# A change to a kernel

A Trainium2 kernel in raw Bass. Each change is traced through the code before it is run; then its result is given, and at the end why.

## The inputs

From the reference program:

~~~python
D_MODEL = 1024
BATCH = 1
SEQ = 512
DEPTH = 2
N_MIXERS = 4
D_FF = 2816
NORM_EPS = 1e-6
N_SUBLAYERS = 3
N_ADA = 3 * N_SUBLAYERS
POOL_WINDOWS = (2, 4, 8, 16)
POOL_GROUP = D_MODEL // len(POOL_WINDOWS)
POOL_MAX_W = max(POOL_WINDOWS)
FOX_HEADS = 16
FOX_HEAD_DIM = D_MODEL // FOX_HEADS
FOX_BLOCK = 128
S5_GROUP = 16
S5_GROUPS = D_MODEL // S5_GROUP
S5_STATE = 64
S5_DT_MIN = 1e-3
S5_DT_MAX = 1e-1
CONV_WIDTH = 3
LAYERS_PER_MIXER = tuple(len(range(m, DEPTH, N_MIXERS)) for m in range(N_MIXERS))
N_BRANCH = 4
BRANCH_WIDTH = 256
MLA_HEADS = 4
MLA_Q_LORA = 384
MLA_KV_LORA = 128
MLA_NOPE = 64
MLA_ROPE = 32
MLA_V = 64
FNET_GROUPS = 4
FNET_GROUP_DIM = 64
DIFF_HEADS = 4
DIFF_HEAD_DIM = 32
HGRN_HEADS = 4
HGRN_KEY_DIM = 64
HGRN_VAL_DIM = 64
HGRN_CHUNK = 64
D_FF_2 = -(-8 * D_MODEL // (3 * 256)) * 256
ROPE_THETA = 10000.0
Q_BLOCK = 128
EPS = 1e-6
IN_TOTAL = sum(IN_WIDTHS)
_drawn_inputs = setup_inputs
def setup_inputs(seed=0):
    out = dict(first_inputs(seed))
    for name, value in second_inputs(seed + 1).items():
        if name != "x":
            out[name + "_2"] = value
    return out
def setup_inputs(seed=0):
    import zlib
    import numpy as np
    out = dict(_drawn_inputs(seed))
    spreads = {}
    factors = {'norm_g': 3.896,
     'pool_scale': 3.194,
     'fox_q_gain': 8.0,
     'fox_k_gain': 8.0,
     'ln_mix_2': 3.004,
     'mla_g_qa_2': 8.0,
     'mla_g_kva_2': 8.0,
     'mla_g_qn_2': 8.0,
     'mla_g_kn_2': 8.0,
     'diff_g_qn_2': 8.0,
     'diff_g_kn_2': 8.0,
     'diff_g_sub_2': 33.15,
     'hgrn_g_on_2': 30.564,
     'ln_ffn_2': 4.047,
     'diff_lk2_2': 3.165}
    for name, (base, spread) in spreads.items():
        noise = np.random.default_rng([zlib.crc32(name.encode()), seed]).standard_normal(out[name].shape)
        drawn = base * np.exp(spread * noise) if base else spread * noise
        out[name] = jnp.asarray(drawn.astype(out[name].dtype))
    for name, factor in factors.items():
        out[name] = (out[name] * factor).astype(out[name].dtype)
    return out
~~~

## The kernel

This version passes the check below. Parts that the changes do not touch are left out, as marked.

~~~python
from contextlib import ExitStack
import numpy as np
import concourse.bass as bass
from concourse import mybir
F32 = mybir.dt.float32
F32R = mybir.dt.float32r
BF16 = mybir.dt.bfloat16
U8 = mybir.dt.uint8
ALU = mybir.AluOpType
ACT = mybir.ActivationFunctionType
AX = mybir.AxisListType
P = 128
S = 512
D = 1024
DC = D // P
FF = 2816
FC = FF // P
TB = S // P
LAYERS = 2
EPS = 1e-6
STAGES = 4
WORDS = 8 * P
DOWN_K = [(0, 8), (8, 8), (16, 6)]
# ... lines 24 to 29 left out
    col, at = {}, 0
# ... lines 31 to 34 left out
        col[name] = at
# ... lines 36 to 43 left out
        self.unit = 0
        self.pair = 0
        self.xchunk = 0
# ... lines 47 to 50 left out
        self.item = 0
        self.block = 0
        self.head = 0
        self.opair = 0
        self.qk = 0
        self.turn = 0
        self.split_o = 0
        self.part = 0
# ... lines 59 to 62 left out
def build(nc, A, out):
    ctx = ExitStack()
    with ctx:
        def sem(name):
            return ctx.enter_context(nc.semaphore(name))
# ... lines 68 to 78 left out
        CH = S * 4
# ... lines 80 to 89 left out
        h_hi = at("h_hi", [P, DC * S], F32R, "h")
        h_lo = at("h_lo", [P, DC * S], F32R, "h", DC * CH)
# ... lines 92 to 103 left out
        sq = at("sq", [P, 2 * S], F32, "pairs", 4 * CH)
# ... lines 105 to 114 left out
        ident, ones, blk64, blk32, rot32, rot96, mask = (
            consts[:, CONST[c]:CONST[c] + P] for c in ("ident", "ones", "blk64", "blk32", "rot32", "rot96", "mask"))
        dft = consts[:, CONST["dft"]:CONST["dft"] + 2 * P]
        negident_r = small("negident_r", 16, F32R)
        ident_bf = small("ident_bf", P, BF16)
        mask_bf = small("mask_bf", P, BF16)
# ... lines 121 to 125 left out
        nmax = small("nmax", 16)
        rsum = small("rsum", 16)
        rinv = small("rinv", 16)
# ... lines 129 to 133 left out
        eps = small("eps", 1)
        bank = [ctx.enter_context(nc.psum_tensor(f"bank{i}", [P, S], F32)) for i in range(8)]
        GATE, UP, Y, STAT, MODS = bank[0:2], bank[2:4], bank[4:6], bank[6], bank[7]
# ... lines 137 to 142 left out
        unit_done = sem("unit_done")
# ... lines 144 to 147 left out
        x_written = sem("x_written")
# ... lines 149 to 168 left out
        z_ready = sem("z_ready")
# ... lines 170 to 175 left out
        gln_ready = sem("gln_ready")
        grstd_ready = sem("grstd_ready")
        gnormed = sem("gnormed")
        score_ready = sem("score_ready")
        nmax_ready = sem("nmax_ready")
        exp_ready = sem("exp_ready")
        p_scaled = sem("p_scaled")
        turned = sem("turned")
        pt_ready = [sem("pt_ready_even"), sem("pt_ready_odd")]
        head_done = sem("head_done")
        qk_hi_ready = sem("qk_hi_ready")
# ... lines 187 to 192 stand in the diff
        cum_ready = sem("cum_ready")
        part_done = sem("part_done")
# ... lines 195 to 220 left out
        def chunk(t, i, n=1):
            if isinstance(i, int):
                return t[:, i * S:(i + n) * S]
            return t[:, bass.ds(i * S, n * S)]
# ... lines 225 to 236 left out
        def rbuf(i, rows):
            return chunk((sg, prod)[i % 4 // 2], i % 2)[0:rows]
        def wk(i, m=1):
            return work[:, i * S:(i + m) * S]
        def rk(i):
# ... lines 242 to 255 stand in the diff
            return rk((FOX_QH if kind == "q" else FOX_KH) + c % 2)
        def fox_low(kind, c):
            return rk(FOX_AT[kind] + c % 2)
        fox_cum_parts = rk(FOX_CUM + 1)
        fox_cum_high = [(wk(FOX_CUM)[0:16], fox_cum_parts[r:r + 16]) for r in (0, 64)]
        fox_cum_low = [(wk(FOX_CUM)[0:16], fox_cum_parts[0:16], fox_cum_parts[r + 32:r + 48]) for r in (0, 64)]
        o_hi = at("o_hi", [P, 8 * S], F32R, "work", 28 * CH)
        o_lo = at("o_lo", [P, 8 * S], F32R, "work", 36 * CH)
# ... lines 264 to 269 left out
        def ex(i, m=1):
            return extra[:, i * S:(i + m) * S]
# ... lines 272 to 303 left out
        def diff_attention():
            def rows(m):
# ... lines 306 to 318 left out
        LEVELS = [256, 128, 64, 32, 16, 8, 4, 2, 1, 0]
# ... lines 320 to 323 left out
        def h_scores(hp, c):
            return ex(c) if hp == 0 else (ex(4), ex(5), wk(26), wk(27))[c]
        def fox_head(h):
            r = slice((h % 2) * 64, (h % 2) * 64 + 64)
            c = h // 2
# ... lines 329 to 336 stand in the diff
                return A["ffn_w_in"][l, s], A["ffn_w_out"][l, s]
            return A["w_gate_up_2"][i - 4], A["w_down_2"][i - 4]
# ... lines 339 to 346 left out
        def _(sp):
# ... lines 348 to 357 left out
            def ada_load(m, v, back=0):
# ... lines 359 to 365 left out
                rows = A["ada_w"][n.vec // 9, k * P:(k + 1) * P]
# ... lines 367 to 483 left out
                def link(ins):
                    chain[0] += 1
                    ins.then_inc(win_ready, 1)
                    pool.wait_ge(win_ready, chain[0])
# ... lines 488 to 506 left out
        def _(act):
            n = Tally()
            def convert(rel, i=0, per=STAGES):
# ... lines 510 to 513 left out
                act.wait_ge(w_loaded[slot], 16 * (u // STAGES + 1) + 16 * (per // STAGES) * i)
                if not (isinstance(i, int) and i == 0 and u < 2):
                    act.wait_ge(unit_done, per * i + u - 1)
                nc.scalar.activation(w_hi[:, w * WORDS:(w + 1) * WORDS], stage[:, slot * WORDS:(slot + 1) * WORDS],
                                     ACT.Copy).then_inc(w_hi_ready, 1)
            def squares(d, i=0, per=0):
# ... lines 520 to 525 stand in the diff
                nc.scalar.activation(chunk(sq, d % 2), chunk(x, d + per * i), ACT.Square).then_inc(sq_ready, 1)
            def norm():
                act.wait_ge(stat_ready, n.norm + 1)
                nc.scalar.activation(rstd[:], STAT[:], ACT.Ln, scale=1.0 / D, bias=eps[:, 0:1]).then_inc(ln_ready, 1)
                act.wait_ge(ln_ready, n.norm + 1)
                nc.scalar.activation(rstd[:], rstd[:], ACT.Exp, scale=-0.5).then_inc(rstd_ready, 1)
                n.norm += 1
            def normed(shift):
                for k in range(DC):
                    e = (n.norm - 1) * DC + k
                    act.wait_ge(t_ready, e + 1)
                    nc.scalar.activation(chunk(h_hi, k), chunk(sg, k % 2), ACT.Identity,
                                         bias=shift[:, k:k + 1]).then_inc(h_hi_ready, 1)
            def ffn(i):
# ... lines 540 to 556 left out
                def step_out(j):
                    for c in range(12):
                        last = j == 1 and c == 11
# ... lines 560 to 648 left out
            def output_product(count=DC):
                for d in range(count - 1):
                    convert(d + 2)
                    squares(d)
                squares(count - 1)
                convert(count + 1)
                n.unit += count
                n.xchunk += DC
            def pool_mixer():
                act.dma_start(wk(POOL_R, 4).rearrange("p (g t) -> p g t", g=4), A["window_rc"].partition_broadcast(P)) \
                    .then_inc(rc_loaded, 16)
                for k in range(DC):
                    e = (n.norm - 1) * DC + k
                    act.wait_ge(t_ready, e + 1)
                    nc.scalar.activation(wk(POOL_H + k), chunk(sg, k % 2), ACT.Identity,
                                         bias=shift_of(1)[:, k:k + 1]).then_inc(h_hi_ready, 1)
# ... lines 665 to 675 left out
                n.unit += 4
                n.xchunk += DC
# ... lines 678 to 734 stand in the diff
                nc.scalar.activation(prod[0:16, 0:S], prod[0:16, 0:S], ACT.Exp).then_inc(gate_steps, 1)
                act.wait_ge(gate_steps, 2)
                nc.scalar.activation(prod[0:16, 0:S], prod[0:16, 0:S], ACT.Ln, bias=ones[0:16, 0:1]) \
# ... lines 738 to 770 stand in the diff
                n.square += 2 * DC
                n.block += TB * 2 * DC
                n.turn += TB * 2 * DC
                n.head += 2 * DC
                n.opair += DC
                output_product()
            def parts(dsts):
                for dst in dsts:
                    rows, cols = dst.shape
                    act.wait_ge(part_done, n.part + 1)
                    nc.scalar.activation(dst, bank[n.z % 4][0:rows, 0:cols], ACT.Copy).then_inc(z_ready, 1)
                    n.part += 1
                    n.z += 1
            def splits(srcs, oc):
                for c, src in enumerate(srcs):
                    nc.scalar.activation(chunk(o_hi, oc + c), src, ACT.Copy).then_inc(split_hi, 1)
# ... lines 787 to 832 left out
            def mix(l):
# ... lines 834 to 855 left out
                small_norms(diff_sub_norms)
                act.wait_ge(gnormed, n.item)
# ... lines 858 to 863 stand in the diff
                recurrence(0)
                recurrence(1)
# ... lines 866 to 868 left out
                def step(j):
                    for nn in range(2):
                        for c, (kind, d) in enumerate(MERGE_UNITS):
                            rel = nn * 10 + c
# ... lines 873 to 922 left out
        def _(dve):
            n = Tally()
            chain = [0]
            def link(ins):
                chain[0] += 1
                ins.then_inc(dve_chain, 1)
                dve.wait_ge(dve_chain, chain[0])
# ... lines 930 to 997 left out
            def residual(d, y, i=0, per=0):
                cd = coef[:, d + per * i:d + per * i + 1]
                nc.vector.scalar_tensor_tensor(chunk(x, d + per * i), y, cd, chunk(x, d + per * i),
                                               ALU.mult, ALU.add).then_inc(x_written, 1)
            def ffn(i, s):
# ... lines 1003 to 1035 left out
                for j in range(2):
                    for c in range(12):
                        last = j == 1 and c == 11
                        if not last:
                            convert(c + 2, j, 12)
                        if c % 3 == 2:
                            dve.wait_ge(unit_done, n.unit + 12 * j + c + 1)
                            residual(c // 3, Y[(c // 3) % 2][:], j, 4)
                        if last:
                            convert(c + 2, j, 12)
                n.unit += 3 * DC
            def converts(count):
# ... lines 1048 to 1060 stand in the diff
                q = n.square
                rows = it["rows"]
                if q >= 2:
                    dve.wait_ge(gsum_done, q - 1)
                nc.vector.tensor_tensor(chunk(sq, q % 2)[0:rows], it["srcs"][a][0:rows], it["srcs"][a][0:rows],
                                        ALU.mult).then_inc(gsq_ready, 1)
# ... lines 1067 to 1083 left out
                            ins = nc.vector.scalar_tensor_tensor(dst[0:it["rows"]], src[0:it["rows"]],
                                                                 gn[0:it["rows"]], r, ALU.mult, ALU.mult)
# ... lines 1086 to 1093 left out
            def attention(at_):
                heads, causal = at_["heads"], at_["causal"]
                mp = len(heads[0]["maps"])
                def width(b):
                    return (b + 1) * P if causal else S
                def maxima(h):
                    for a in range(mp):
                        for b in range(TB):
                            e = n.block + (h * mp + a) * TB + b
                            col = (h % 2) * 8 + a * 4 + b
                            dve.wait_ge(score_ready, e + 1)
                            nc.vector.tensor_reduce(nmax[:, col:col + 1], bank[b][:, 0:width(b)], AX.X, ALU.max,
                                                    negate=True).then_inc(nmax_ready, 1)
# ... lines 1107 to 1196 left out
                    link(nc.vector.tensor_tensor(t, bank[4 + n.rot % 2][0:r["rows"], :], r["sin"], ALU.mult))
# ... lines 1198 to 1376 left out
            def fox(s):
                def low_weights(kind, c):
                    convert(fox_unit[kind, c] + 2)
                def squared(kind, c):
                    q = 2 * c + (kind == "k")
                    dve.wait_ge(z_ready, fox_unit[kind, c] + 1)
                    if q >= 2:
                        dve.wait_ge(gsum_done, q - 1)
                    src = fox_raw(kind, c)
                    nc.vector.tensor_tensor(chunk(sq, q % 2), src, src, ALU.mult).then_inc(gsq_ready, 1)
                def normed(kind, c):
                    item = 2 * c + (kind == "k")
                    dve.wait_ge(grstd_ready, item + 1)
                    gn = sgain[:, 0:1] if kind == "q" else vec[:, VEC["fox_k"]:VEC["fox_k"] + 1]
                    nc.vector.scalar_tensor_tensor(fox_raw(kind, c), fox_raw(kind, c), gn, rbuf(item, P), ALU.mult,
                                                   ALU.mult).then_inc(gnormed, 1)
                def low(src, hi, lo):
                    dve.wait_ge(qk_hi_ready, n.qk + 1)
                    nc.vector.tensor_tensor(lo, src, hi.bitcast(F32), ALU.subtract).then_inc(qk_ready, 1)
# ... lines 1396 to 1429 stand in the diff
                dve.wait_ge(z_ready, 1)
                f, cum = wk(FOX_F)[0:16], wk(FOX_CUM)[0:16]
                link(nc.vector.tensor_scalar(f, f, vec[0:16, VEC["fox_b"]:VEC["fox_b"] + 1], None, ALU.add))
                link(nc.vector.tensor_scalar(prod[0:16, S:2 * S], f, -1.0, None, ALU.mult))
                nc.vector.tensor_tensor(prod[0:16, 0:S], f, prod[0:16, S:2 * S], ALU.min).then_inc(gate_steps, 1)
                low_weights("q", 0)
                squared("q", 0)
                dve.wait_ge(gate_steps, 3)
                link(nc.vector.scalar_tensor_tensor(f, f, 0.0, prod[0:16, 0:S], ALU.min, ALU.subtract))
# ... lines 1439 to 1478 stand in the diff
                n.square += 2 * DC
                n.block += TB * 2 * DC
                n.turn += TB * 2 * DC
# ... lines 1482 to 1488 stand in the diff
            link(nc.vector.tensor_copy(ident_bf[:], ident))
            link(nc.vector.tensor_copy(hmask[:], wk(40, 2)))
            link(nc.vector.memset(negident_r[:].bitcast(F32), 0.0))
            for r in (0, 32, 64, 96):
                link(nc.vector.tensor_scalar(negident_r[r:r + 16, :], ident[r:r + 16, r:r + 16], -1.0, None, ALU.mult))
            nc.vector.tensor_copy(mask_bf[:], mask).then_inc(consts_set, 1)
            logits = vec[:, VEC["lb"]:VEC["lb"] + 8].rearrange("p (a l c) -> p a l c", a=2, l=2)
            big = lbw[:, 0:4].rearrange("p (a c) -> p a c", a=2)
            first = lbw[:, 4:8].rearrange("p (a c) -> p a c", a=2)
# ... lines 1498 to 1539 left out
        def _(pe):
            n = Tally()
            def products(dst, rel, ks, hi, lo, first, last, i=0, per=STAGES, cols=P, col=0, more=False):
                u = n.unit + rel
                w = u % 2
                pe.wait_ge(w_lo_ready, per * i + u + 1)
                for a, k in enumerate(ks):
                    at_ = w * WORDS + a * cols + col
                    wh, wl = w_hi[:, at_:at_ + P], w_lo[:, at_:at_ + P]
                    nc.tensor.matmul(dst, wh, chunk(hi, k), start=first and a == 0, stop=False)
                    nc.tensor.matmul(dst, wh, chunk(lo, k), start=False, stop=False)
                    ins = nc.tensor.matmul(dst, wl, chunk(hi, k), start=False, stop=last and a == len(ks) - 1)
                if not more:
                    ins.then_inc(unit_done, 1)
# ... lines 1554 to 1678 left out
                    def turn(kc):
                        t = n.turn + 4 * h + kc
                        if t >= 2:
                            pe.wait_ge(pt_ready[t % 2], t // 2)
                        for b in range(kc if causal else 0, TB):
                            ins = nc.tensor.transpose(bank[4 + t % 2][:, b * P:(b + 1) * P],
                                                      at_["p"](h, 0)[:, b * S + kc * P:b * S + (kc + 1) * P], ident)
                        ins.then_inc(turned, 1)
                    def weigh(kc):
                        t = n.turn + 4 * h + kc
                        lo = kc * P if causal else 0
                        pe.wait_ge(pt_ready[t % 2], t // 2 + 1)
                        ins = nc.tensor.matmul(ob[rows:rows + 64, lo:S], heads[h]["v"][kc], at_["pt"](kc)[:, lo:S],
                                               start=kc == 0, stop=kc == TB - 1)
                        if kc == TB - 1:
                            ins.then_inc(head_done, 1)
# ... lines 1695 to 1710 left out
            def output_product(hi, lo, ready, count):
                for d in range(DC):
                    if d >= 2:
                        pe.wait_ge(x_written, n.xchunk + d - 1)
                    if d == 0:
                        for k in range(DC):
                            pe.wait_ge(ready, count + k + 1)
                            products(Y[0][:], 0, (k,), hi, lo, k == 0, k == DC - 1, col=k * P, more=k < DC - 1)
                    else:
                        products(Y[d % 2][:], d, range(DC), hi, lo, True, True)
                n.unit += DC
# ... lines 1722 to 1738 left out
                    nc.tensor.matmul(bank[4 + n.rot % 2][0:r["rows"], :], r["rot"], xc, start=True, stop=True) \
# ... lines 1740 to 1780 left out
            def mix(l):
# ... lines 1782 to 1844 left out
                def step(j):
                    for nn in range(2):
                        for c, (kind, d) in enumerate(MERGE_UNITS):
                            rel = nn * 10 + c
# ... lines 1849 to 1853 left out
                            else:
                                if isinstance(j, int) and j == 0 and rel == 1:
                                    pe.wait_ge(split_ready, n.split)
                                    pe.wait_ge(o_ready, n.opair)
                                if not (isinstance(j, int) and j == 0 and n.merge + nn * DC + d == 0):
                                    pe.wait_ge(gated_ready, 16 * j + n.merge + nn * DC + d)
                                for m in range(4):
                                    ks = (4 * j + 2 * nn, 4 * j + 2 * nn + 1)
                                    products(bank[4 + m][:], rel, ks, o_hi, o_lo, True, True, j, 20, cols=4 * P,
                                             col=m * P, more=m < 3)
                looped(pe, 2, step)
                n.unit += 40
# ... lines 1866 to 1964 stand in the diff
                n.square += 2 * DC
                n.block += TB * 2 * DC
                n.turn += TB * 2 * DC
# ... lines 1968 to 1974 stand in the diff
                if d >= 4:
                    pe.wait_ge(x_written, d - 3)
                for t in range(TB):
                    ins = nc.tensor.transpose(bank[d % 4][:, t * P:(t + 1) * P],
                                              xin[:, t * D + d * P:t * D + (d + 1) * P], ident)
# ... lines 1980 to 2015 left out
        for kind in ("ffn0", ("pool", "fox")[l], "ffn1"):
# ... lines 2017 to 2061 left out
    first = (i % 32) < 16
# ... lines 2063 to 2069 left out
    scale = (i[:, None] // 64 == i[None] // 64) / np.sqrt(64.0 * S)
# ... lines 2071 to 2086 left out
def kernel(**inputs):
# ... lines 2088 to 2094 left out
    A = {name: nc.dram_tensor(f"in_{name}", a.shape, mybir.dt.from_np(a.dtype), kind="ExternalInput").ap()
# ... lines 2096 to 2100 left out
~~~

## The check

Each version is built for the chip and then run in the instruction-level simulator with its race detector on. The run must end, and the outputs must be finite and agree with the reference within bounds. A version can fail by a data race, a semaphore race, a deadlock, NaN or inf, wrong values, a read of memory that it has not written, or a refusal by the build. The simulator fills memory that was never written with NaN and refuses most reads of bytes that still belong to an earlier tile.

## Change 1, to the kernel above

~~~diff
--- before.py
+++ after.py
@@ -187,6 +187,9 @@
         qk_ready = sem("qk_ready")
         o_hi_ready = sem("o_hi_ready")
         o_ready = sem("o_ready")
+        fox_turned = sem("fox_turned")
+        fox_pt_act = sem("fox_pt_act")
+        fox_pt_dve = sem("fox_pt_dve")
         gate_steps = sem("gate_steps")
         v_turned = sem("v_turned")
         v_ready = sem("v_ready")
@@ -242,14 +245,35 @@
             return work_r[:, i * S:(i + 1) * S]
         POOL_H, POOL_W, POOL_R, POOL_P = 0, 8, 24, 28
         POOL_Y = bank[4:6] + bank[0:4] + bank[6:8]
-        FOX_Q, FOX_QH, FOX_K, FOX_KH, FOX_V, FOX_P, FOX_T, FOX_F, FOX_CUM = 0, 2, 4, 6, 8, 10, 18, 22, 23
+        FOX_Q, FOX_QH, FOX_K, FOX_KH, FOX_V, FOX_P, FOX_F, FOX_CUM = 0, 2, 4, 6, 8, 10, 18, 19
         fox_order = [("f", 0), ("q", 0), ("k", 0), ("v", 0), ("q", 1)]
         for pair_ in range(DC - 1):
             fox_order += [("k", pair_ + 1), ("v", pair_ + 1)] + ([("q", pair_ + 2)] if pair_ + 2 < DC else [])
         fox_unit = {what: rel for rel, what in enumerate(fox_order)}
         FOX_AT = {"q": FOX_Q, "k": FOX_K, "v": FOX_V}
-        def fox_bank(rel):
-            return bank[6 + (rel % 2 if rel < 5 else 0)]
+        def fox_bank(kind, c):
+            return bank[3 if kind != "f" and c % 2 == (kind == "k") else 6]
+        FOX_PAIRS = [((1, 0), (3, 1)), ((2, 0), (2, 1)), ((3, 0), (1, 1)), ((0, 0), (0, 1))]
+        FOX_READS = [((3, 1), 2, 1), ((3, 0), 5, 2), ((1, 0), 6, 4), ((1, 1), 6, 4), ((2, 0), 7, 6), ((0, 0), 7, 6),
+                     ((2, 1), 8, 8), ((0, 1), 8, 8)]
+        def fox_scores(b, r):
+            if b == 3:
+                return bank[4 * r][:]
+            if b == 1:
+                return bank[2][:, r * 256:r * 256 + 256]
+            return bank[1 + 4 * r][:, 0:3 * P] if b == 2 else bank[1 + 4 * r][:, 3 * P:S]
+        def fox_turns(kc, r):
+            if kc == 0:
+                return bank[4 * r][:]
+            if kc == 2:
+                return bank[2][:, r * 256:r * 256 + 256]
+            return bank[1 + 4 * r][:, 0:3 * P] if kc == 1 else bank[1 + 4 * r][:, 3 * P:S]
+        def fox_pt(kc, r):
+            if kc == 2:
+                return ex(2)[:, r * 256:r * 256 + 256]
+            if kc == 0:
+                return ex(3 * r)
+            return ex(1 + 3 * r)[:, 0:3 * P] if kc == 1 else ex(1 + 3 * r)[:, 3 * P:S]
         def fox_raw(kind, c):
             return wk(FOX_AT[kind] + c % 2)
         def fox_high(kind, c):
@@ -329,8 +353,6 @@
             v = [fox_raw("v", c)[:, t * P + (h % 2) * 64:t * P + (h % 2) * 64 + 64] for t in range(TB)]
             return dict(q=(fox_high("q", c)[r], fox_low("q", c)[r]), k=(fox_high("k", c)[r], fox_low("k", c)[r]),
                         v=v, p=wk(FOX_P + 4 * (h % 2), 4))
-        def fox_pt(kc):
-            return wk(FOX_T + kc)
         def ffn_weights(i):
             if i < 4:
                 l, s = i // 2, i % 2
@@ -520,6 +542,8 @@
                 if n.norm == N_NORMS:
                     return
                 e = n.xchunk + d
+                if d + per * i == DC - 1:
+                    nc.scalar.preload_act_table_set("natural_log_exp_and_others")
                 act.wait_ge(x_written, per * i + e + 1)
                 if d + per * i >= 2:
                     act.wait_ge(ss_added, (DC - 1) * (n.xchunk // DC) + d + per * i - 1)
@@ -678,57 +702,55 @@
             def fox():
                 def evict(kind, c):
                     rel = fox_unit[kind, c]
+                    act.wait_ge(unit_done, n.unit + rel + 1)
+                    if kind != "f" and c >= 2:
+                        if kind == "v":
+                            act.wait_ge(head_done, 2 * c - 2)
+                        else:
+                            act.wait_ge(score_ready, 8 * (c - 1))
+                    rows = 16 if kind == "f" else P
+                    dst = wk(FOX_F) if kind == "f" else fox_raw(kind, c)
+                    nc.scalar.activation(dst[0:rows], fox_bank(kind, c)[0:rows, :], ACT.Copy).then_inc(z_ready, 1)
                     convert(rel + 2)
-                    act.wait_ge(unit_done, n.unit + rel + 1)
-                    if kind == "f":
-                        nc.scalar.activation(wk(FOX_F)[0:16], fox_bank(rel)[0:16, :], ACT.Copy).then_inc(z_ready, 1)
-                        return
-                    if kind == "q" and c >= 2:
-                        act.wait_ge(score_ready, TB * (2 * c - 2))
-                    if kind == "k" and c >= 2:
-                        act.wait_ge(score_ready, TB * (2 * c - 2))
-                    if kind == "v" and c >= 2:
-                        act.wait_ge(head_done, 2 * c - 2)
-                    nc.scalar.activation(fox_raw(kind, c), fox_bank(rel)[:], ACT.Copy).then_inc(z_ready, 1)
                 def inverse_root(kind, c):
                     item = 2 * c + (kind == "k")
                     act.wait_ge(gsum_done, item + 1)
                     if item >= 4:
                         act.wait_ge(gnormed, item - 3)
                     r = rbuf(item, P)
-                    nc.scalar.activation(r, bank[3][:], ACT.Ln, scale=1.0 / 64, bias=eps[:, 0:1]).then_inc(gln_ready, 1)
+                    nc.scalar.activation(r, fox_bank(kind, c)[:], ACT.Ln, scale=1.0 / 64, bias=eps[:, 0:1]) \
+                        .then_inc(gln_ready, 1)
                     act.wait_ge(gln_ready, item + 1)
                     nc.scalar.activation(r, r, ACT.Exp, scale=-0.5).then_inc(grstd_ready, 1)
                 def high(kind, c):
                     act.wait_ge(gnormed, 2 * c + (kind == "k") + 1)
                     if c >= 2:
-                        act.wait_ge(score_ready, TB * (2 * c - 2))
+                        act.wait_ge(score_ready, 8 * (c - 1))
                     nc.scalar.activation(fox_high(kind, c), fox_raw(kind, c), ACT.Copy).then_inc(qk_hi_ready, 1)
                 def turned_v(c):
                     act.wait_ge(v_turned, c + 1)
-                    nc.scalar.activation(fox_raw("v", c), bank[3][:], ACT.Copy).then_inc(v_ready, 1)
-                def exps(h):
-                    if h >= 2:
-                        act.wait_ge(turned, 4 * (h - 1))
-                    for b in range(TB):
-                        e = h * TB + b
+                    nc.scalar.activation(fox_raw("v", c), fox_bank("v", c)[:], ACT.Copy).then_inc(v_ready, 1)
+                def exps(c):
+                    if c:
+                        act.wait_ge(fox_turned, 5 * c)
+                    for (b, r), _, most in FOX_READS:
                         width = (b + 1) * P
-                        col = (h % 2) * 8 + b
-                        act.wait_ge(nmax_ready, e + 1)
-                        nc.scalar.activation(fox_head(h)["p"][:, b * S:b * S + width], bank[e % 3][:, 0:width], ACT.Exp,
+                        col = r * 4 + b
+                        act.wait_ge(nmax_ready, 8 * c + most)
+                        nc.scalar.activation(wk(FOX_P + 4 * r, 4)[:, b * S:b * S + width], fox_scores(b, r), ACT.Exp,
                                              bias=nmax[:, col:col + 1],
                                              accum_out=rsum[:, col:col + 1]).then_inc(exp_ready, 1)
-                def copies(h):
-                    for kc in (0, 2):
-                        t = 4 * h + kc
-                        act.wait_ge(turned, t + 1)
-                        if h:
-                            act.wait_ge(head_done, h)
-                        nc.scalar.activation(fox_pt(kc)[:, kc * P:S], bank[4 + t % 2][:, kc * P:S], ACT.Copy) \
-                            .then_inc(pt_ready[0], 1)
-                    if h % 2:
-                        act.wait_ge(head_done, h + 1)
-                        nc.scalar.activation(chunk(o_hi, h // 2), bank[7][:], ACT.Copy).then_inc(o_hi_ready, 1)
+                def copies(c):
+                    if c:
+                        act.wait_ge(head_done, 2 * c)
+                    for r in range(2):
+                        act.wait_ge(fox_turned, 5 * c + r + 1)
+                        nc.scalar.activation(fox_pt(0, r), fox_turns(0, r), ACT.Copy).then_inc(fox_pt_act, 1)
+                    act.wait_ge(fox_turned, 5 * c + 5)
+                    nc.scalar.activation(ex(2), bank[2][:], ACT.Copy).then_inc(fox_pt_act, 1)
+                def split_out(c):
+                    act.wait_ge(head_done, 2 * c + 2)
+                    nc.scalar.activation(chunk(o_hi, c), bank[7][:], ACT.Copy).then_inc(o_hi_ready, 1)
                 evict("f", 0)
                 evict("q", 0)
                 act.wait_ge(gate_steps, 1)
@@ -738,33 +760,34 @@
                     .then_inc(gate_steps, 1)
                 evict("k", 0)
                 inverse_root("q", 0)
-                evict("v", 0)
                 inverse_root("k", 0)
-                turned_v(0)
                 high("q", 0)
                 for cum in fox_cum_high:
                     split_high(cum_ready, 1, *cum)
+                evict("v", 0)
                 high("k", 0)
                 evict("q", 1)
-                exps(0)
-                inverse_root("q", 1)
+                turned_v(0)
                 for c in range(DC):
-                    exps(2 * c + 1)
-                    if c + 1 < DC:
+                    more = c + 1 < DC
+                    if more:
+                        inverse_root("q", c + 1)
+                    exps(c)
+                    if more:
+                        high("q", c + 1)
                         evict("k", c + 1)
-                    copies(2 * c)
-                    if c + 1 < DC:
-                        high("q", c + 1)
                         inverse_root("k", c + 1)
+                        high("k", c + 1)
+                        if c + 2 == DC:
+                            copies(c)
                         evict("v", c + 1)
-                        turned_v(c + 1)
-                        high("k", c + 1)
-                        exps(2 * c + 2)
+                    if c + 2 != DC:
+                        copies(c)
                     if c + 2 < DC:
                         evict("q", c + 2)
-                    copies(2 * c + 1)
-                    if c + 2 < DC:
-                        inverse_root("q", c + 2)
+                    if more:
+                        turned_v(c + 1)
+                    split_out(c)
                 n.unit += len(fox_order)
                 n.z += len(fox_order)
                 n.item += 2 * DC
@@ -858,6 +881,7 @@
                 splits([wk(DIFF_O + c) for c in range(2)], 4)
                 project([(wk(c), P) for c in range(4)])
                 project([(wk(c), P) for c in range(4, 10)], ACT.Sigmoid)
+                nc.scalar.preload_act_table_set("natural_log_exp_and_others")
                 act.wait_ge(f_ready, l + 1)
                 nc.scalar.activation(wk(H_F, 4), wk(H_F, 4), ACT.Ln).then_inc(lnf_ready, 1)
                 parts([token_rows(H_V, t) for t in range(TB)])
@@ -1048,13 +1072,13 @@
                 for c in range(count):
                     convert(c + 2)
                 n.unit += count
-            def output_product():
+            def output_product(dsts=[Y[d % 2] for d in range(DC)]):
                 for d in range(DC - 1):
                     convert(d + 2)
                     dve.wait_ge(unit_done, n.unit + d + 1)
-                    residual(d, Y[d % 2][:])
+                    residual(d, dsts[d][:])
                 dve.wait_ge(unit_done, n.unit + DC)
-                residual(DC - 1, Y[(DC - 1) % 2][:])
+                residual(DC - 1, dsts[DC - 1][:])
                 convert(DC + 1)
                 n.unit += DC
             def square(it, a):
@@ -1396,34 +1420,30 @@
                     n.qk += 1
                 def low_of(kind, c):
                     low(fox_raw(kind, c), fox_high(kind, c), fox_low(kind, c))
-                def maxima(h):
-                    for b in range(TB):
-                        e = h * TB + b
-                        col = (h % 2) * 8 + b
-                        dve.wait_ge(score_ready, e + 1)
-                        nc.vector.tensor_reduce(nmax[:, col:col + 1], bank[e % 3][:, 0:(b + 1) * P], AX.X, ALU.max,
-                                                negate=True).then_inc(nmax_ready, 1)
-                def normalise(h):
-                    col = (h % 2) * 8
-                    dve.wait_ge(exp_ready, (h + 1) * TB)
-                    link(nc.vector.reciprocal(rinv[:, col:col + 4], rsum[:, col:col + 4]))
-                    for b in range(TB):
-                        p = fox_head(h)["p"][:, b * S:b * S + (b + 1) * P]
-                        nc.vector.tensor_scalar(p, p, rinv[:, col + b:col + b + 1], None, ALU.mult) \
-                            .then_inc(p_scaled, 1)
-                def copies(h):
-                    for kc in (1, 3):
-                        t = 4 * h + kc
-                        dve.wait_ge(turned, t + 1)
-                        if h:
-                            dve.wait_ge(head_done, h)
-                        nc.vector.tensor_copy(fox_pt(kc)[:, kc * P:S], bank[4 + t % 2][:, kc * P:S]) \
-                            .then_inc(pt_ready[1], 1)
-                    if h % 2:
-                        c = h // 2
-                        dve.wait_ge(o_hi_ready, c + 1)
-                        nc.vector.tensor_tensor(chunk(o_lo, c), bank[7][:], chunk(o_hi, c).bitcast(F32),
-                                                ALU.subtract).then_inc(o_ready, 1)
+                def maxima(c, first, last):
+                    for i, ((b, r), scored, _) in enumerate(FOX_READS):
+                        if first <= i < last:
+                            col = r * 4 + b
+                            dve.wait_ge(score_ready, 8 * c + scored)
+                            nc.vector.tensor_reduce(nmax[:, col:col + 1], fox_scores(b, r), AX.X, ALU.max,
+                                                    negate=True).then_inc(nmax_ready, 1)
+                def normalise(c):
+                    dve.wait_ge(exp_ready, 8 * c + 8)
+                    link(nc.vector.reciprocal(rinv[:, 0:8], rsum[:, 0:8]))
+                    for (b, r), _, _ in FOX_READS:
+                        p = wk(FOX_P + 4 * r, 4)[:, b * S:b * S + (b + 1) * P]
+                        col = r * 4 + b
+                        nc.vector.tensor_scalar(p, p, rinv[:, col:col + 1], None, ALU.mult).then_inc(p_scaled, 1)
+                def copies(c):
+                    if c:
+                        dve.wait_ge(head_done, 2 * c)
+                    for r in range(2):
+                        dve.wait_ge(fox_turned, 5 * c + r + 3)
+                        nc.vector.tensor_copy(ex(1 + 3 * r), bank[1 + 4 * r][:]).then_inc(fox_pt_dve, 1)
+                def split_out(c):
+                    dve.wait_ge(o_hi_ready, c + 1)
+                    nc.vector.tensor_tensor(chunk(o_lo, c), bank[7][:], chunk(o_hi, c).bitcast(F32),
+                                            ALU.subtract).then_inc(o_ready, 1)
                 link(nc.vector.tensor_scalar(sgain[:, 0:1], vec[:, VEC["fox_q"]:VEC["fox_q"] + 1], 64.0 ** -0.5, None,
                                              ALU.mult))
                 low_weights("f", 0)
@@ -1439,40 +1459,40 @@
                 link(nc.vector.memset(prod[0:16, S:2 * S], 1.0))
                 link(nc.vector.memset(fox_cum_parts.bitcast(F32), 0.0))
                 nc.vector.tensor_tensor_scan(cum, prod[0:16, S:2 * S], f, 0.0, ALU.mult, ALU.add).then_inc(cum_ready, 1)
+                squared("k", 0)
                 low_weights("k", 0)
-                squared("k", 0)
                 normed("q", 0)
-                low_weights("v", 0)
                 normed("k", 0)
                 low_of("q", 0)
                 for cum in fox_cum_low:
                     low(*cum)
+                low_weights("v", 0)
                 low_of("k", 0)
+                squared("q", 1)
                 low_weights("q", 1)
-                squared("q", 1)
-                maxima(0)
-                normed("q", 1)
                 for c in range(DC):
-                    normalise(2 * c)
-                    maxima(2 * c + 1)
-                    if c + 1 < DC:
+                    more = c + 1 < DC
+                    maxima(c, 0, 2)
+                    if more:
+                        normed("q", c + 1)
+                    maxima(c, 2, 8)
+                    if more:
+                        squared("k", c + 1)
+                    normalise(c)
+                    if more:
                         low_weights("k", c + 1)
-                        squared("k", c + 1)
-                    copies(2 * c)
-                    if c + 1 < DC:
                         low_of("q", c + 1)
                         normed("k", c + 1)
+                        low_of("k", c + 1)
+                        if c + 2 == DC:
+                            copies(c)
                         low_weights("v", c + 1)
-                        low_of("k", c + 1)
-                    normalise(2 * c + 1)
-                    if c + 1 < DC:
-                        maxima(2 * c + 2)
+                    if c + 2 != DC:
+                        copies(c)
                     if c + 2 < DC:
+                        squared("q", c + 2)
                         low_weights("q", c + 2)
-                        squared("q", c + 2)
-                    copies(2 * c + 1)
-                    if c + 2 < DC:
-                        normed("q", c + 2)
+                    split_out(c)
                 n.unit += len(fox_order)
                 n.z += len(fox_order)
                 n.item += 2 * DC
@@ -1482,7 +1502,7 @@
                 n.head += 2 * DC
                 n.opair += DC
                 coefficients(s)
-                output_product()
+                output_product([bank[3], bank[6]] + [Y[d % 2] for d in range(2, DC)])
             link(nc.vector.memset(zero[:], 0.0))
             link(nc.vector.memset(eps[:], EPS))
             dve.wait_ge(consts_loaded, 48)
@@ -1866,99 +1886,109 @@
                 n.merge += 32
                 output_product(m_hi, m_lo, m_ready, DC * l)
             def fox():
-                def unit(kind, c):
-                    rel = fox_unit[kind, c]
-                    pe.wait_ge(z_ready, rel - 1 if rel < 5 else rel)
-                    products(fox_bank(rel)[:], rel, range(DC), h_hi, h_lo, True, True)
+                def unit(kind, c, k0=0, k1=DC):
+                    if k0 == 0:
+                        if kind == "k":
+                            pe.wait_ge(v_ready, c) if c else pe.wait_ge(z_ready, 1)
+                        elif kind == "v":
+                            pe.wait_ge(gln_ready, 2 * c + 1)
+                        else:
+                            pe.wait_ge(gln_ready, 2 * c)
+                    products(fox_bank(kind, c)[:], fox_unit[kind, c], range(k0, k1), h_hi, h_lo, k0 == 0, k1 == DC,
+                             col=k0 * P, more=k1 < DC)
                 def stat(kind, c):
                     item = 2 * c + (kind == "k")
                     pe.wait_ge(gsq_ready, item + 1)
-                    if item:
-                        pe.wait_ge(gln_ready, item)
-                    if kind == "q" and c:
-                        pe.wait_ge(v_ready, c)
-                    nc.tensor.matmul(bank[3][:], blk64, chunk(sq, item % 2), start=True, stop=True) \
+                    nc.tensor.matmul(fox_bank(kind, c)[:], blk64, chunk(sq, item % 2), start=True, stop=True) \
                         .then_inc(gsum_done, 1)
                 def turn_v(c):
                     pe.wait_ge(z_ready, fox_unit["v", c] + 1)
-                    pe.wait_ge(gln_ready, 2 * c + 2)
                     for t in range(TB):
-                        ins = nc.tensor.transpose(bank[3][:, t * P:(t + 1) * P], fox_raw("v", c)[:, t * P:(t + 1) * P],
-                                                  ident)
+                        ins = nc.tensor.transpose(fox_bank("v", c)[:, t * P:(t + 1) * P],
+                                                  fox_raw("v", c)[:, t * P:(t + 1) * P], ident)
                     ins.then_inc(v_turned, 1)
-                def scores(h):
-                    if h % 2 == 0:
-                        pe.wait_ge(qk_ready, 4 + h)
-                    head = fox_head(h)
-                    for b in range(TB):
-                        e = h * TB + b
-                        width = (b + 1) * P
-                        if e >= 3:
-                            pe.wait_ge(exp_ready, e - 2)
-                        q_hi, q_lo = (part[:, b * P:(b + 1) * P] for part in head["q"])
-                        k_hi, k_lo = (part[:, 0:width] for part in head["k"])
-                        dst = bank[e % 3][:, 0:width]
-                        nc.tensor.matmul(dst, q_hi, k_hi, start=True, stop=False)
-                        nc.tensor.matmul(dst, q_hi, k_lo, start=False, stop=False)
-                        nc.tensor.matmul(dst, q_lo, k_hi, start=False, stop=False)
-                        r = h % 2 * 64
-                        minus = negident_r[r:r + 48, h:h + 1].to_broadcast([48, P])
-                        nc.tensor.matmul(dst, minus, fox_cum_parts[r:r + 48, 0:width], start=False, stop=False)
-                        nc.tensor.matmul(bank[e % 3][:, b * P:width], ident_bf[:], mask_bf[:], start=False, stop=True) \
-                            .then_inc(score_ready, 1)
-                def outputs(h):
-                    pe.wait_ge(p_scaled, (h + 1) * TB)
-                    head = fox_head(h)
-                    rows = (h % 2) * 64
-                    c = h // 2
-                    def turn(kc):
-                        t = 4 * h + kc
-                        if t >= 2:
-                            pe.wait_ge(pt_ready[t % 2], t // 2)
-                        for b in range(kc, TB):
-                            ins = nc.tensor.transpose(bank[4 + t % 2][:, b * P:(b + 1) * P],
-                                                      head["p"][:, b * S + kc * P:b * S + (kc + 1) * P], ident)
-                        ins.then_inc(turned, 1)
-                    def weigh(kc):
-                        t = 4 * h + kc
-                        pe.wait_ge(pt_ready[t % 2], t // 2 + 1)
-                        ins = nc.tensor.matmul(bank[7][rows:rows + 64, kc * P:S], head["v"][kc],
-                                               fox_pt(kc)[:, kc * P:S], start=kc == 0, stop=kc == TB - 1)
-                        if kc == TB - 1:
-                            ins.then_inc(head_done, 1)
-                    if h % 2 == 0:
-                        pe.wait_ge(v_ready, c + 1)
-                        if c:
-                            pe.wait_ge(o_ready, c)
-                    turn(0)
-                    for kc in range(1, TB):
-                        turn(kc)
-                        weigh(kc - 1)
-                    weigh(TB - 1)
-                first_pair([bank[6][:], bank[7][:]], (16, P))
-                unit("k", 0)
+                def scores(c):
+                    pe.wait_ge(qk_ready, 4 + 2 * c)
+                    def term(b, r, t):
+                        dst, width = fox_scores(b, r), (b + 1) * P
+                        at_ = slice(r * 64, r * 64 + 64)
+                        q_hi, q_lo = (part[at_, b * P:(b + 1) * P] for part in (fox_high("q", c), fox_low("q", c)))
+                        k_hi, k_lo = (part[at_, 0:width] for part in (fox_high("k", c), fox_low("k", c)))
+                        if t == 0:
+                            nc.tensor.matmul(dst, q_hi, k_hi, start=True, stop=False)
+                        elif t == 1:
+                            nc.tensor.matmul(dst, q_hi, k_lo, start=False, stop=False)
+                        elif t == 2:
+                            nc.tensor.matmul(dst, q_lo, k_hi, start=False, stop=False)
+                        elif t == 3:
+                            h = 2 * c + r
+                            minus = negident_r[r * 64:r * 64 + 48, h:h + 1].to_broadcast([48, P])
+                            nc.tensor.matmul(dst, minus, fox_cum_parts[r * 64:r * 64 + 48, 0:width], start=False,
+                                             stop=False)
+                        else:
+                            nc.tensor.matmul(dst[:, b * P:width], ident_bf[:], mask_bf[:], start=False, stop=True) \
+                                .then_inc(score_ready, 1)
+                    for pair in FOX_PAIRS:
+                        if pair[1] == (1, 1):
+                            pe.wait_ge(score_ready, 8 * c + 1)
+                        for t in range(5):
+                            for b, r in pair:
+                                term(b, r, t)
+                def turns(c):
+                    pe.wait_ge(p_scaled, 8 * c + 8)
+                    for kcs in ((0,), (1, 3), (2,)):
+                        for r in range(2):
+                            for kc in kcs:
+                                for b in range(kc, TB):
+                                    p = wk(FOX_P + 4 * r + b)[:, kc * P:(kc + 1) * P]
+                                    ins = nc.tensor.transpose(fox_turns(kc, r)[:, (b - kc) * P:(b - kc + 1) * P], p,
+                                                              ident)
+                            if kcs != (2,) or r:
+                                ins.then_inc(fox_turned, 1)
+                def weigh(c):
+                    pe.wait_ge(v_ready, c + 1)
+                    if c:
+                        pe.wait_ge(o_ready, c)
+                    for kc in (0, 1, 3, 2):
+                        for r in range(2):
+                            if kc == 1:
+                                pe.wait_ge(fox_pt_dve, 2 * c + r + 1)
+                            elif kc != 3:
+                                pe.wait_ge(fox_pt_act, 3 * c + (3 if kc else r + 1))
+                            rows = slice(r * 64, r * 64 + 64)
+                            v = fox_raw("v", c)[:, kc * P + r * 64:kc * P + r * 64 + 64]
+                            ins = nc.tensor.matmul(bank[7][rows, kc * P:S], v, fox_pt(kc, r), start=kc == 0,
+                                                   stop=kc == 2)
+                            if kc == 2:
+                                ins.then_inc(head_done, 1)
+                first_pair([fox_bank("f", 0)[:], fox_bank("q", 0)[:]], (16, P))
+                unit("k", 0, 0, 5)
                 stat("q", 0)
-                unit("v", 0)
+                unit("k", 0, 5)
+                unit("v", 0, 0, 5)
                 stat("k", 0)
+                unit("v", 0, 5)
+                unit("q", 1)
                 turn_v(0)
-                unit("q", 1)
-                scores(0)
                 stat("q", 1)
-                for c in range(DC):
-                    scores(2 * c + 1)
-                    if c + 1 < DC:
-                        unit("k", c + 1)
-                    outputs(2 * c)
-                    if c + 1 < DC:
-                        stat("k", c + 1)
-                        unit("v", c + 1)
-                        turn_v(c + 1)
-                        scores(2 * c + 2)
+                for c in range(DC - 1):
+                    scores(c)
+                    unit("k", c + 1)
+                    unit("v", c + 1, 0, 5)
+                    stat("k", c + 1)
                     if c + 2 < DC:
-                        unit("q", c + 2)
-                    outputs(2 * c + 1)
+                        unit("v", c + 1, 5)
+                        unit("q", c + 2, 0, 4)
+                        turns(c)
+                        unit("q", c + 2, 4)
+                    else:
+                        turns(c)
+                        unit("v", c + 1, 5)
+                    turn_v(c + 1)
+                    weigh(c)
                     if c + 2 < DC:
                         stat("q", c + 2)
+                scores(DC - 1)
                 n.unit += len(fox_order)
                 n.z += len(fox_order)
                 n.item += 2 * DC
@@ -1968,7 +1998,22 @@
                 n.head += 2 * DC
                 n.opair += DC
                 n.qk += 2 * DC + 2
-                output_product(o_hi, o_lo, o_ready, 0)
+                early = (bank[3], bank[6])
+                pe.wait_ge(v_ready, DC)
+                for d in range(2):
+                    for k in range(DC - 1):
+                        pe.wait_ge(o_ready, k + 1)
+                        products(early[d][:], d, (k,), o_hi, o_lo, k == 0, False, col=k * P, more=True)
+                turns(DC - 1)
+                weigh(DC - 1)
+                pe.wait_ge(o_ready, DC)
+                for d in range(2):
+                    products(early[d][:], d, (DC - 1,), o_hi, o_lo, False, True, col=(DC - 1) * P)
+                for d in range(2, DC):
+                    if d >= 4:
+                        pe.wait_ge(x_written, n.xchunk + d - 1)
+                    products(Y[d % 2][:], d, range(DC), o_hi, o_lo, True, True)
+                n.unit += DC
             pe.wait_ge(consts_loaded, 48)
             pe.wait_ge(x_loaded, 16)
             for d in range(DC):
~~~

### Trace

1. Hunks in order.
   - Semaphores `fox_turned`, `fox_pt_act`, `fox_pt_dve` are added.
   - The work map drops `FOX_T` and moves `FOX_F` and `FOX_CUM` to 18 and 19. `fox_bank` now picks bank 3 or 6. `fox_scores` and `fox_turns` use banks 0, 1, 2, 4, 5; `fox_pt` uses `ex(0)` to `ex(4)`. The old `fox_pt` goes.
   - `squares` and the mixer gain `preload_act_table_set`.
   - ACT fox: per-pair exps, copies and split; the increments of `pt_ready[0]` go.
   - DVE `output_product` takes `dsts`; DVE fox is per pair; the increments of `pt_ready[1]` go.
   - PE fox: interleaved scores, `turns` and `weigh` on the new semaphores; the increments of `turned` go; the output product starts early in banks 3 and 6.

2. Are the score banks safe? `score_ready` rises in the order (1,0), (3,1), (2,0), (2,1), (3,0), (1,1), (0,0), (0,1), as 1 to 8. Bank 2 is read at 6, after both of its writers. Bank 1 is read at 7 and bank 5 at 8, bank 4 at 2 and bank 0 at 5. ACT's third number (1, 2, 4, 4, 6, 6, 8, 8) lets ACT in only after DVE has read every part of that bank. No two engines meet in one bank.

3. Could two row tiles write one bank together? (1,0) uses rows 0-63 in bank 2, and (1,1) uses rows 64-127 in the same bank. `pe.wait_ge(score_ready, 8 * c + 1)` stands between them. The interleaved partners lie in different banks. Each start in a shared bank comes after the bank's previous group has finished, so clearing its bits harms nothing.

4. Banks 3 and 6: q_c and v_c share one, k_c has the other, and f is in 6. Trip 0: k0 (bank 6) waits `z_ready` 1, so f is evicted. v0 (bank 3) waits `gln_ready` 1, so q0's Ln has read the bank. q1 (bank 6) waits `gln_ready` 2, k0's Ln. k1 (bank 3) waits `v_ready` 1. Each stat waits `gsq_ready`, which follows the eviction. For c=6, v7 waits `gln_ready` 15, which is q7's Ln. The rotation holds.

5. Does the prelude stall? k0's second half waits for stat q0, which needs DVE's square of q0, which needs `z_ready` 2 and conversion 3; ACT does both before waiting for k0. `inverse_root("k", 0)` needs stat k0, behind v0's first half, which needs only `gln_ready` 1. DVE's `low_weights("v", 0)` needs ACT's conversion 5 after v0, and `low_of("k", 0)` needs the high part ACT makes next. The orders agree.

6. Middle trip, c=1. `exps(1)` waits `fox_turned` 5, so p is free. Then `high("q", 2)` waits `gnormed` 5, and DVE gives that between its two maxima ranges. `evict("k", 2)` waits `score_ready` 8, already reached. `turns(1)` waits `p_scaled` 16, from `normalise(1)`. `weigh(1)` waits `fox_pt_act` 4, 5, 6 and `fox_pt_dve` 3, 4, which `copies(1)` supplies, and `o_ready` 1. It waits on every copy, so `scores(2)` finds the turn banks read. For c=6, copies come before `evict("v", 7)`, and PE likewise turns before finishing v7. No cycle.

7. Shapes in `weigh`: widths 512, 384, 256, 128 match `fox_pt`. Bank 7 holds two open groups, r=0 on partitions 0-63 and r=1 on 64-127. The Trainium skill's PSUM page gives the zero region of a first matmul as the bank times the quadrants written, so these starts do not disturb each other. Where `extra` is placed is left out; `h_scores` uses `ex(4)` and `ex(5)`, so five chunks exist.

8. Early output product: `n.unit` has risen by 25, so units 25 and 26 use conversions made by k7 and v7. Bank 6 is free by `v_ready` 8. Bank 3 is free because `scores(7)` waited `qk_ready` 18, after k7's Ln. Seven k-terms use `o_ready` up to 7, given by `split_out(6)` before the last pair; the eighth waits 8. `residual` reads banks 3 and 6 in the same order. It closes.

9. Removed blocks take their increments with them; which waits remain? Old PE fox ended each turn with `ins.then_inc(turned, 1)`, 64 in all. Old ACT and DVE copies raised `pt_ready[0]` and `pt_ready[1]`, two per head over 16 heads, 32 each. The new code raises `fox_turned`, `fox_pt_act` and `fox_pt_dve` instead. Who else counts the old ones? The generic `attention` on PE: `t = n.turn + 4 * h + kc`, then `if t >= 2: pe.wait_ge(pt_ready[t % 2], t // 2)`.

10. Was the tally in fox reset to match? The lines `n.turn += TB * 2 * DC` stand after the fox loops on ACT, DVE and PE. The PE hunk covers old lines 1866 to 1964 and the next begins at 1968 with `n.head`, so `n.turn` lies between them, unedited. The ACT and DVE copies also fall outside the hunks. After fox, `n.turn` is still 4 * 2 * 8 = 64.

11. Does attention run after fox? Fox waits on absolute values such as `pe.wait_ge(score_ready, 8 * c + 1)` and `dve.wait_ge(z_ready, 1)`, with no `n.block` or `n.z` added, while attention adds `n.block`. So fox is the first user of these semaphores. The layer order `("pool", "fox")[l]` places it in the first model, and the second model's mixer holds attention. The final call order is left out, but these counts fit only that order.

12. Run the first head of the later attention: h=0, kc=0, t=64. PE waits `pt_ready[0]` at 32. Before the change fox had left exactly 32 there. Now nothing has incremented it, since attention's own copies need a turn that PE has not issued. PE stops. The other engines then wait on `turned` or on later PE work, and the run cannot end.

13. The other tallies are sound: `score_ready`, `nmax_ready`, `exp_ready` and `p_scaled` each get 64, `head_done` 16, `gsq_ready` 16, agreeing with `n.block`, `n.head` and `n.square`. Only the turn counters are short. The preload call's signature is not shown and the Trainium skill does not say.

14. Weighing: banks, ordering and shapes inside fox close. The stall at the second model's first attention is met on every schedule, since the needed increments no longer exist while `n.turn` still counts them. The forecast is a deadlock, with PE waiting for `pt_ready[0]` to reach 32.

Verdict before the run: it deadlocks (chance of passing: 4 in 100).

### Result

The version deadlocked.

~~~text
DeadlockException: Deadlock detected!
simulate(): machine quiescent with 53 timeline(s) still parked — deadlock:
  core 0 I-1200: parked on SemWait { wait: SyncWait { sync_type: semaphore, id: 107, ant_name: Some("w_hi_ready"), wait_mode: sem_ge_imm, wait_value: Some(319), wait_reg: None }, receive_overhead_ns: 0 }
  core 0 I-16187: parked on SemWait { wait: SyncWait { sync_type: semaphore, id: 164, ant_name: Some("pt_ready_even"), wait_mode: sem_ge_imm, wait_value: Some(32), wait_reg: None }, receive_overhead_ns: 29 }
~~~

## Trying a fix

Steps 9 to 12 found it: `pt_ready_even` parked at 32 is `turn(0)` at t = 64, after the change removed fox's increments; the other printed park, `w_hi_ready` at 319, likely follows. The repair must drop fox's three `n.turn` additions, since fox no longer uses those counters.

~~~diff
--- before.py
+++ after.py
@@ -794,5 +794,4 @@
                 n.square += 2 * DC
                 n.block += TB * 2 * DC
-                n.turn += TB * 2 * DC
                 n.head += 2 * DC
                 n.opair += DC
@@ -1499,5 +1498,4 @@
                 n.square += 2 * DC
                 n.block += TB * 2 * DC
-                n.turn += TB * 2 * DC
                 n.head += 2 * DC
                 n.opair += DC
@@ -1995,5 +1993,4 @@
                 n.square += 2 * DC
                 n.block += TB * 2 * DC
-                n.turn += TB * 2 * DC
                 n.head += 2 * DC
                 n.opair += DC
~~~

With `n.turn` at 0 on ACT, DVE and PE, attention starts at t = 0, which agrees with counters that fox leaves at 0. The first two turns now skip their bank wait; `p_scaled` and the fox completion should already order banks 4 and 5. What remains is a left-out use of `n.turn`, or a race or wrong value after attention that the deadlock hid. The odds favour a pass. Chance of passing: 86 in 100.

The patched version passed the check.

The pass confirms that fox's three tally lines were the fault; the patched version was not run on a chip. The patch cures it, adds no wait and gives up no part of the change. Only the first two later turns lose a bank wait, one that old fox's increments already met. The three hunks were tested together, so none is proven alone. That banks 4 and 5 are ordered through `p_scaled` rests partly on left-out lines.

## Why change 1 failed

The rule comes from the code: a wait computed from a tally is met only if the increments that the tally stands for are really issued. Until the change, the copies in fox raised each of the two `pt_ready` semaphores twice per head over 16 heads, so the kept tally lines were right. A chip would hang too (not run), since the later copies that would raise the semaphore need the turn that this wait holds back; the Trainium skill's page on debugging hangs lists unsatisfiable waits as a cause.

The trace in hindsight. The forecast of a deadlock was right, and it named the wait that is printed. Steps 9, 10 and 12 decided it, and they hold.

Step 10 placed the kept lines by hunk boundaries; the patch matched them on all three engines. Step 11 inferred the call order, which is left out; the message and the pass together show that a wait counted from `n.turn` came after fox. Steps 2 to 8 found no fault inside fox; the patched version leaves fox's new banks and semaphores as they were and passes, which bears that out in the simulator only.

To carry over. When a change moves a block to new semaphores and removes its increments of shared ones, check that every engine's running tally for those shared semaphores is lowered by the same count, and compute the first later wait that uses it.
